# A change to a kernel

A Trainium2 kernel in raw Bass. Each change is traced through the code before it is run; then its result is given, and at the end why.

## The inputs

From the reference program:

~~~python
D_MODEL = 1024
BATCH = 1
SEQ = 512
DEPTH = 2
HEAD_DIM = 64
EPS = 1e-6
NEG = -1e30
A_HEADS = 8
A_PATTERNS = ((128, 1), (512, 4), (2048, 16))
A_BLOCK = 128
B_HEADS = 4
B_VDIM = 2 * HEAD_DIM
Q_BLOCK = 128
ATT_IN = 3 * A_HEADS * HEAD_DIM + 2 * (2 * B_HEADS * HEAD_DIM) + B_HEADS * B_VDIM
ATT_OUT = A_HEADS * HEAD_DIM + B_HEADS * B_VDIM
C_CHUNK = 128
C_GROUPS = 8
C_WIDTH = 2 * D_MODEL
C_GROUP_DIM = C_WIDTH // C_GROUPS
PEER_HEADS = 8
PEER_NKEYS = 128
PEER_EXPERTS = PEER_NKEYS * PEER_NKEYS
PEER_TOPK = 16
PEER_DKEY = 256
PEER_TOKEN_BLOCK = 128
kernel_name = 'hybrid_dilated_diff_sgu_peer'
_drawn_inputs = setup_inputs
def setup_inputs(seed: int = 0) -> dict:
    key = jax.random.key(seed)
    keys = list(jax.random.split(key, 32))
    ne = (DEPTH + 1) // 2
    no = DEPTH // 2
    def nrm(shape, scale):
        return jax.random.normal(keys.pop(), shape, jnp.float32) * scale
    def gain(shape):
        return 1.0 + nrm(shape, 0.02)
    return {
        'x': nrm((BATCH, SEQ, D_MODEL), 1.0),
        'attn_norm_g': gain((ne, D_MODEL)),
        'attn_w_in': nrm((ne, D_MODEL, ATT_IN), D_MODEL ** -0.5),
        'a_q_gain': gain((ne, HEAD_DIM)),
        'a_k_gain': gain((ne, HEAD_DIM)),
        'b_q_gain': gain((ne, 2, HEAD_DIM)),
        'b_k_gain': gain((ne, 2, HEAD_DIM)),
        'lam_q1': nrm((ne, HEAD_DIM), 0.1),
        'lam_k1': nrm((ne, HEAD_DIM), 0.1),
        'lam_q2': nrm((ne, HEAD_DIM), 0.1),
        'lam_k2': nrm((ne, HEAD_DIM), 0.1),
        'b_sub_gain': gain((ne, B_VDIM)),
        'attn_w_out': nrm((ne, ATT_OUT, D_MODEL), ATT_OUT ** -0.5),
        'sgu_norm_g': gain((no, D_MODEL)),
        'sgu_w_in': nrm((no, D_MODEL, 2 * C_WIDTH), D_MODEL ** -0.5),
        'sgu_v_gain': gain((no, C_WIDTH)),
        'sgu_w_spatial': nrm((no, C_GROUPS, C_CHUNK, C_CHUNK), 0.5 * C_CHUNK ** -0.5),
        'sgu_b_spatial': 1.0 + nrm((no, C_GROUPS, C_CHUNK), 0.1),
        'sgu_w_out': nrm((no, C_WIDTH, D_MODEL), C_WIDTH ** -0.5),
        'ffn_norm_g': gain((DEPTH, D_MODEL)),
        'peer_w_query': nrm((DEPTH, D_MODEL, PEER_HEADS * PEER_DKEY), D_MODEL ** -0.5),
        'peer_sub_keys': nrm((DEPTH, PEER_HEADS, 2, PEER_NKEYS, PEER_DKEY // 2), (PEER_DKEY // 2) ** -0.5),
        'peer_down': nrm((DEPTH, PEER_EXPERTS, D_MODEL), D_MODEL ** -0.5),
        'peer_up': nrm((DEPTH, PEER_EXPERTS, D_MODEL), PEER_HEADS ** -0.5),
    }
def setup_inputs(seed=0):
    import zlib
    import numpy as np
    out = dict(_drawn_inputs(seed))
    spreads = {}
    factors = {'a_q_gain': 4.673, 'a_k_gain': 4.399, 'sgu_norm_g': 3.098, 'sgu_v_gain': 6.929}
    for name, (base, spread) in spreads.items():
        noise = np.random.default_rng([zlib.crc32(name.encode()), seed]).standard_normal(out[name].shape)
        drawn = base * np.exp(spread * noise) if base else spread * noise
        out[name] = __import__('jax').numpy.asarray(drawn.astype(out[name].dtype))
    for name, factor in factors.items():
        out[name] = (out[name] * factor).astype(out[name].dtype)
    return out
~~~

## The kernel

This version passes the check below. Parts that the changes do not touch are left out, as marked.

~~~python
from contextlib import ExitStack
import concourse.bass as bass
from concourse import mybir
F32 = mybir.dt.float32
F32R = mybir.dt.float32r
U32 = mybir.dt.uint32
ALU = mybir.AluOpType
ACT = mybir.ActivationFunctionType
AX = mybir.AxisListType
P = 128
T = 512
TT = T // P
D = 1024
DC = D // P
EPS = 1e-6
# ... lines 16 to 20 left out
HEADS_A = 8
HEADS_B = 4
DH = 64
# ... lines 24 to 33 left out
ATT_QK, ATT_V, ATT_OUT = 16, 8, 8
# ... lines 35 to 37 left out
N_PEER = [ATT_QK + ATT_V + ATT_OUT, 0]
# ... lines 39 to 41 left out
G_ATT, G_FFN, G_SGU, G_V, G_QK, G_SUB = 0, 8, 24, 32, 48, 64
# ... lines 43 to 58 left out
def build(nc, weight_tiles, down0, down1, up0, up1, x_t, gains, key_t, masks, consts, lam_in, ws_t, b_sp, out_t):
    hid_dram = nc.dram_tensor("hid_scratch", [GROUPS, P, GROUP * TD], F32, kind="Internal").ap()
    gate_dram = nc.dram_tensor("gate_scratch", [GROUPS, P, GATE_BLOCKS, GROUP * GBLOCK], F32, kind="Internal").ap()
    down_rows, up_rows = [down0, down1], [up0, up1]
    with ExitStack() as ctx:
        def sb(name, shape, dt=F32):
            return ctx.enter_context(nc.sbuf_tensor(name, shape, dt))
        def sem(name):
            return ctx.enter_context(nc.semaphore(name))
        xt = sb("residual", [P, DC, T])
        raw = sb("raw_ring", [P, RING, TILE])
        wh = sb("weights_hi", [P, WRING, TILE], F32R)
        wl = sb("weights_lo", [P, WRING, TILE], F32R)
        rows = sb("gathered_rows", [P, 2, TILE])
        oph = sb("operand_hi", [P, 2, DC, T], F32R)
        opl = sb("operand_lo", [P, 2, DC, T], F32R)
        arena = sb("arena", [P, 16384])
        side = sb("side", [P, 2048])
# ... lines 77 to 83 stand in the diff
        sq = arena[:, 12288:13312].rearrange("p (b t) -> p b t", b=2)
        nrm = arena[:, 13824:15872].rearrange("p (b t) -> p b t", b=NORM_RING)
        sq_sum = arena[:, 15872:16384]
        raw_loaded = [sem(f"raw_loaded{b}") for b in range(RING)]
        hi_split, lo_pool, lo_dve, tiles_done = sem("hi_split"), sem("lo_pool"), sem("lo_dve"), sem("tiles_done")
        down_gathered = [sem(f"down_gathered{b}") for b in range(DOWN_RING)]
        up_gathered = [sem(f"up_gathered{b}") for b in range(UP_RING)]
        consts_loaded, masks_loaded = sem("consts_loaded"), sem("masks_loaded")
        x_loaded = [sem(f"x_loaded{b}") for b in range(2)]
        out_stored = sem("out_stored")
        class Sems:
            pass
        NORM = {"squared": DC, "summed": DC - 2, "totalled": 1, "mean": 1, "root": 1, "inverse": 1, "scaled": DC, "hi": DC, "lo_even": DC // 2, "lo_odd": DC // 2, "spread": 1}
        (n_squared, n_summed, n_totalled, n_mean, n_root, n_inverse, n_scaled, n_hi, n_lo_even, n_lo_odd, n_spread) = (
            sem("norm_" + k) for k in NORM)
# ... lines 99 to 114 left out
        def peer_sems(tag):
            s = Sems()
            s.keys_loaded, s.q_copied, s.scored, s.score_copied = (sem(tag + k) for k in ("_keys_loaded", "_q_copied", "_scored", "_score_copied"))
            s.dve, s.top_shifted, s.top_exp, s.routed = (sem(tag + k) for k in ("_dve", "_top_shifted", "_top_exp", "_routed"))
            s.turned, s.turn_copied, s.equals, s.g_scaled, s.experts = (
                sem(tag + k) for k in ("_turned", "_turn_copied", "_equals", "_g_scaled", "_experts"))
            s.gelu_done, s.onehots, s.gate_made, s.gate_copied = (sem(tag + k) for k in ("_gelu_done", "_onehots", "_gate_made", "_gate_copied"))
            s.dotted, s.hid_g, s.w_made, s.w_turned, s.w_copied, s.z_cleared, s.z_ready = (
                sem(tag + k) for k in ("_dotted", "_hid_g", "_w_made", "_w_turned", "_w_copied", "_z_cleared", "_z_ready"))
            s.quads, s.acc_copied, s.acc_turned, s.rows_added = (sem(tag + k) for k in ("_quads", "_acc_copied", "_acc_turned", "_rows_added"))
            s.hid_stored = [sem(f"{tag}_hid_stored{b}") for b in range(2)]
            s.gate_stored = [sem(f"{tag}_gate_stored{b}") for b in range(2)]
            s.group_loaded = [sem(f"{tag}_group_loaded{b}") for b in range(2)]
            s.gated, s.gated_hi, s.gated_lo, s.added = (sem(tag + k) for k in ("_gated", "_gated_hi", "_gated_lo", "_added"))
            return s
        peer = peer_sems("peer")
# ... lines 131 to 136 stand in the diff
            sem("mix_" + k) for k in ("sq", "sum", "mean", "root", "inv", "out_made", "spread", "scaled", "hi", "lo", "added"))
        (g_ws_loaded, g_ws, g_v, g_vsq, g_vs, g_vroot, g_vscaled, g_u, g_gate, g_tmp, g_y, y_hi, y_lo, g_added) = (
            sem("sgu_" + k) for k in ("ws_loaded", "ws", "v", "vsq", "vs", "vroot", "vscaled", "u", "gate", "tmp", "y", "hi", "lo", "added"))
        block = ctx.enter_context(nc.Block())
        def wait_lo(eng, n):
            eng.wait_ge(lo_dve if LO_ON_DVE[n] else lo_pool, LO_COUNT[n])
        def load_tile(sp, n):
            if n >= RING:
                wait_lo(sp, n - RING)
            sp.dma_start(raw[:, n % RING, :], weight_tiles[n]).then_inc(raw_loaded[n % RING], 16)
        def split_hi(act, n):
            if n >= WRING:
                act.wait_ge(tiles_done, n - WRING + 1)
            act.wait_ge(raw_loaded[n % RING], n // RING * 16 + 16)
            act.copy(wh[:, n % WRING, :], raw[:, n % RING, :]).then_inc(hi_split, 1)
# ... lines 152 to 161 left out
        def normed_step(pe, n, out, s):
# ... lines 163 to 171 left out
            last.then_inc(tiles_done, 1)
        def columns_step(pe, n, out, x_hi, x_lo, start=True, stop=True, ready=None):
# ... lines 174 to 182 left out
            last.then_inc(tiles_done, 1)
        def rows_step(pe, n, banks, kt):
# ... lines 185 to 194 left out
            last.then_inc(tiles_done, 1)
# ... lines 196 to 200 left out
        def norm_square(act, s, c):
            if c >= 3:
                act.wait_ge(s.summed, s.was["summed"] + c - 2)
            act.activation(sq[:, c % 2, :] if c else sq_sum, xt[:, c, :], ACT.Square).then_inc(s.squared, 1)
        def norm_hi(act, s):
            act.wait_ge(s.mean, s.was["mean"] + 1)
            act.activation(root, root, ACT.Sqrt).then_inc(s.root, 1)
# ... lines 208 to 210 left out
        def norm_sum(pool, s, c):
# ... lines 212 to 214 left out
            pool.tensor_tensor(sq_sum, sq_sum, sq[:, c % 2, :], ALU.add).then_inc(s.summed, 1)
# ... lines 216 to 224 left out
        def norm_spread(pe, s):
            pe.wait_ge(s.inverse, s.was["inverse"] + 1)
            for tt in range(TT):
                last = pe.matmul(ps[:, 7, tt * P:(tt + 1) * P], root[:, tt:tt + 1].to_broadcast([P, P]), ident, start=True, stop=True)
            last.then_inc(s.spread, 1)
        def norm_dve(dve, s, col):
            dve.wait_ge(s.totalled, s.was["totalled"] + 1)
            dve.tensor_scalar(root, ps[:, 7, 0:TT], 1.0 / D, EPS, ALU.mult, ALU.add).then_inc(s.mean, 1)
            dve.wait_ge(s.root, s.was["root"] + 1)
            dve.reciprocal(root, root).then_inc(s.inverse, 1)
# ... lines 235 to 238 left out
            for c in range(DC):
                if c >= NORM_RING:
                    wait_norm_lo(dve, s, c - NORM_RING)
                dve.scalar_tensor_tensor(out=nrm[:, c % NORM_RING, :], in0=xt[:, c, :], scalar=gain[:, col + c:col + c + 1], in1=ps[:, 7, :],
                                         op0=ALU.mult, op1=ALU.mult).then_inc(s.scaled, 1)
                if c and c % 2 == 0:
                    odd_lo(c - 1)
            odd_lo(DC - 1)
        def norm_pool(pool, s):
            for c in range(0, DC, 2):
                pool.wait_ge(s.hi, s.was["hi"] + c + 1)
                pool.tensor_tensor(opl[:, 0, c, :], nrm[:, c % NORM_RING, :], oph[:, 0, c, :].bitcast(F32), ALU.subtract).then_inc(s.lo_even, 1)
        qk = arena[:, 0:8192].rearrange("p (s t) -> p s t", s=16)
        vn = arena[:, 8192:12288].rearrange("p (t v) -> p t v", t=TT)
        masked = arena[:, 12288:13312].rearrange("p (b t) -> p b t", b=2)
        expd = arena[:, 13312:14336].rearrange("p (b t) -> p b t", b=2)
        wts = arena[:, 14336:15360].rearrange("p (b t) -> p b t", b=2)
        turned = arena[:, 15360:16384].rearrange("p (b t) -> p b t", b=2)
        mask = side[:, 0:1024].rearrange("p (b t) -> p b t", b=2)
        hd_sq = side[:, 1024:1536]
        hd_rs = side[:, 1536:2048]
        nmax, den, rden = small[:, 0:2], small[:, 2:6], small[:, 20:24]
# ... lines 261 to 266 stand in the diff
        jobs += [("B", h, qt, [32 + 8 * h + 2 * qt, 33 + 8 * h + 2 * qt]) for h in range(HEADS_B) for qt in range(TT)]
        N_UNITS, N_JOBS = len(units), len(jobs)
        N_PAIRS, PAIRS_A = N_UNITS // 2, HEADS_A // 2 * TT
        job_of = [j for j, job in enumerate(jobs) for _ in job[3]]
        V_BANKS = ((4, 6, 7, 0), (1, 2, 3, 5))
        MIXED = 8
        HALF = DC // 2
        QK_A = ATT_QK // 2
        T_V, T_QKB, T_OUT = QK_A, QK_A + ATT_V, ATT_QK + ATT_V
        GROUP_AT = [PAIRS_A + 5 + k for k in range(DC)]
        LAST = N_PAIRS + 7
        def jobs_of(p):
            return [2 * p, 2 * p + 1] if p < PAIRS_A else [2 * PAIRS_A + p - PAIRS_A]
        def qk_chunk(k):
            return k if k < QK_A else QK_A + (k - QK_A) // 2 + (k % 2) * HEADS_B
# ... lines 282 to 288 stand in the diff
            return 4 * c + 6
        def exps(u):
            return (expd if u % 4 < 2 else pair)[:, u % 2, :]
        def b_squares(h):
            return hd_sq if h % 2 == 0 else hd_rs
        def b_roots_of(h):
            return b_roots[:, TT * h:TT * h + TT]
        def mixed(c):
            return qk[:, c if c < 4 else 4 + c, :]
        def attention_sp(sp):
            for n in range(ATT_QK + ATT_V + ATT_OUT):
                load_tile(sp, N_ATT + n)
                if n == RING - 1:
                    sp.dma_start(mask, masks).then_inc(masks_loaded, 16)
        def attention_act(act):
# ... lines 304 to 306 left out
                norm_square(act, an, c)
            for n in range(AHEAD):
                split_hi(act, n)
            norm_hi(act, an)
            act.wait_ge(a_mm, 1)
            act.activation(lam_e, ps[:, 6, 0:2], ACT.Exp).then_inc(a_small, 1)
            def qk_square(k):
                act.wait_ge(tiles_done, qk_tile(k) + 1)
                if k:
                    act.wait_ge(a_summed, k)
                act.activation(hd_sq, ps[:, qk_bank(k), :], ACT.Square).then_inc(a_squared, 1)
            def qk_root(k):
                act.wait_ge(a_mean, k + 1)
                act.activation(hd_rs, hd_rs, ACT.Sqrt).then_inc(a_root, 1)
            for k in range(QK_A):
                ahead_hi(act, N_ATT + k)
                qk_square(k)
                qk_root(k)
            for s in range(ATT_V):
                ahead_hi(act, N_ATT + T_V + s)
                if s % 4 == 3:
                    act.wait_ge(tiles_done, N_ATT + T_V + s + 1)
                    for tt in range(TT):
                        act.copy(vn[:, tt, (s // 4) * 512:(s // 4 + 1) * 512], ps[:, V_BANKS[s // 4][tt], :]).then_inc(v_copied, 1)
            def exp(u):
                kind, h, qt, m = units[u]
                w = (qt + 1) * P
                act.wait_ge(s_masked, u + 1)
                if u >= 4:
                    act.wait_ge(s_weights, job_of[u - 4] + 1)
                act.activation(exps(u)[:, 0:w], masked[:, u % 2, 0:w], ACT.Exp, bias=nmax[:, u % 2:u % 2 + 1], scale=-1.0,
                               accum_out=den[:, u % 4:u % 4 + 1]).then_inc(s_exp, 1)
            def turn_copy(j):
                kind, h, qt, us = jobs[j]
                w = (qt + 1) * P
                act.wait_ge(s_turned, j + 1)
                if j >= 2:
                    act.wait_ge(s_pv, j - 1)
                act.copy(turned[:, j % 2, 0:w], ps[:, 2 + j % 2, 0:w]).then_inc(s_turn_copied, 1)
            def mixed_hi(c):
                if c < 4:
                    act.wait_ge(s_pv_used, c + 1)
                else:
                    act.wait_ge(m_scaled, c - 3)
                act.copy(oph[:, 1, c, :], mixed(c)).then_inc(m_hi, 1)
            for p in range(LAST):
                if p < PAIRS_A and p % 2 == 0:
                    ahead_hi(act, N_ATT + T_QKB + p // 2)
                if p in GROUP_AT[::2]:
                    ahead_hi(act, N_ATT + T_OUT + GROUP_AT.index(p) // 2)
                if p == N_PAIRS + 1:
                    ahead_hi(act, N_ATT + T_OUT + 4)
# ... lines 359 to 371 stand in the diff
                for h in range(HEADS_B):
                    if p == taken_at(4 + h) + 1:
                        act.wait_ge(s_pv_used, 4 + h + 1)
                        if h >= 2:
                            act.wait_ge(b_sum, h - 1)
                        act.activation(b_squares(h), mixed(4 + h), ACT.Square).then_inc(b_sq, 1)
                    if p == taken_at(4 + h) + 2:
                        act.wait_ge(b_mean, h + 1)
                        act.activation(b_roots_of(h), b_roots_of(h), ACT.Sqrt).then_inc(b_root, 1)
                    if p == taken_at(4 + h) + 4:
                        mixed_hi(4 + h)
            for t in range(4):
                if t:
                    ahead_hi(act, N_ATT + T_OUT + 4 + t)
                    for c in (2 * t - 2, 2 * t - 1):
# ... lines 387 to 390 left out
        def attention_pool(pool):
# ... lines 392 to 401 left out
            for p in range(LAST):
                if p < PAIRS_A and p % 2 == 0:
                    ahead_lo(pool, N_ATT + T_QKB + p // 2)
                if p in GROUP_AT[::2]:
                    ahead_lo(pool, N_ATT + T_OUT + GROUP_AT.index(p) // 2)
                if p == N_PAIRS + 1:
# ... lines 408 to 420 left out
        def attention_pe(pe):
# ... lines 422 to 425 left out
            pe.matmul(ps[:, 6, 0:2], ones[0:DH, :], lam_ab, start=True, stop=True).then_inc(a_mm, 1)
            def head_sums(k):
                pe.wait_ge(a_squared, k + 1)
                if k:
                    pe.wait_ge(a_mean, k)
                pe.matmul(ps[:, 5, :], block_ones, hd_sq, start=True, stop=True).then_inc(a_summed, 1)
            for k in range(QK_A):
                if k >= 4:
                    pe.wait_ge(a_qk, k - 3)
                if k == 0:
                    normed_step(pe, N_ATT, ps[:, 0, :], an)
                else:
                    columns_step(pe, N_ATT + k, ps[:, qk_bank(k), :], oph[:, 0], opl[:, 0])
                if k:
                    head_sums(k - 1)
            for s in range(ATT_V):
                if s == 0:
                    pe.wait_ge(a_qk, QK_A - 3)
                if s == 1:
                    head_sums(QK_A - 1)
                if s == 4:
                    pe.wait_ge(a_qk, QK_A)
                rows_step(pe, N_ATT + T_V + s, V_BANKS[s // 4], s % 4)
            def half_step(n, out, base, w0, chunks, start, stop):
                b = n % WRING
                for i in range(HALF):
                    w = w0 + i * P
                    w_hi, w_lo = wh[:, b, w:w + P], wl[:, b, w:w + P]
                    x_hi, x_lo = oph[:, base, chunks + i, :], opl[:, base, chunks + i, :]
                    if base == 1:
                        pe.wait_ge(m_lo, chunks + i + 1)
                    pe.matmul(out, w_hi, x_hi, start=start and i == 0, stop=False)
                    pe.matmul(out, w_hi, x_lo, start=False, stop=False)
                    last = pe.matmul(out, w_lo, x_hi, start=False, stop=stop and i == HALF - 1)
                return last
# ... lines 461 to 471 stand in the diff
                    wait_lo(pe, n)
                half_step(n, ps[:, bank, :], 1, k % 2 * 512, k // DC * HALF, True, True).then_inc(out_made if k % 2 == 0 else tiles_done, 1)
            def scores(p):
                for u in (2 * p, 2 * p + 1):
                    kind, h, qt, m = units[u]
                    if u < 2:
                        pe.wait_ge(v_copied, TT if u == 0 else 2 * TT)
                    else:
                        pe.wait_ge(s_masked, u - 1)
                    if kind == "B" and qt == 0:
                        pe.wait_ge(a_qk, QK_A + 2 * h + 2)
                for u in (2 * p, 2 * p + 1):
                    kind, h, qt, m = units[u]
                    cq, ck, lo = (h // 2, 4 + h // 2, h % 2 * DH) if kind == "A" else (8 + h, 12 + h, m * DH)
                    pe.matmul(ps[:, u % 2, 0:(qt + 1) * P], qk[lo:lo + DH, cq, qt * P:(qt + 1) * P], qk[lo:lo + DH, ck, 0:(qt + 1) * P],
                              start=True, stop=True).then_inc(s_made, 1)
            def turn(j):
                kind, h, qt, us = jobs[j]
                pe.wait_ge(s_weights, j + 1)
                if j >= 2:
                    pe.wait_ge(s_turn_copied, j - 1)
                for kt in range(qt + 1):
                    last = pe.transpose(ps[:, 2 + j % 2, kt * P:(kt + 1) * P], wts[:, j % 2, kt * P:(kt + 1) * P], ident)
                last.then_inc(s_turned, 1)
            def values(p):
                js = jobs_of(p)
                kind, h, qt, us = jobs[js[0]]
                c = h // 2 if kind == "A" else 4 + h
                pe.wait_ge(s_turn_copied, js[-1] + 1)
                if qt == 0:
# ... lines 502 to 508 stand in the diff
                    for j in js:
                        kind, h, qt, us = jobs[j]
                        lo, n, v0 = (h % 2 * DH, DH, h * DH) if kind == "A" else (0, P, 512 + h * P)
                        step = pe.matmul(ps[lo:lo + n, pv_bank(c), qt * P:(qt + 1) * P], vn[:, kt, v0:v0 + n],
                                         turned[:, j % 2, kt * P:(kt + 1) * P], start=kt == 0, stop=kt == qt)
                        if kt == qt:
# ... lines 515 to 533 stand in the diff
                if 2 <= p <= N_PAIRS + 1:
                    values(p - 2)
                for h in range(HEADS_B):
                    if p == taken_at(4 + h) + 2:
# ... lines 538 to 543 stand in the diff
                    if p == taken_at(4 + h) + 3:
                        pe.wait_ge(b_inv, h + 1)
                        for tt in range(TT):
                            last = pe.matmul(ps[:, 7, tt * P:(tt + 1) * P], b_roots_of(h)[:, tt:tt + 1].to_broadcast([P, P]), ident,
                                             start=True, stop=True)
                        last.then_inc(b_spread, 1)
            for k in range(DC):
                if k == 0:
                    pe.wait_ge(s_turn_copied, N_JOBS)
                    pe.wait_ge(s_masked, N_UNITS)
                if k >= 4:
                    pe.wait_ge(att_added, DC + k - 3)
                out_group(DC + k, k % 4)
        def attention_dve(dve):
            dve.wait_ge(consts_loaded, 16 * 3)
            dve.tensor_tensor(lam_ab[:, 0:1], lam_sb[:, 0:1], lam_sb[:, 1:2], ALU.mult).then_inc(a_lam, 1)
            dve.tensor_tensor(lam_ab[:, 1:2], lam_sb[:, 2:3], lam_sb[:, 3:4], ALU.mult).then_inc(a_lam, 1)
            for c0 in (0, 8):
                dve.tensor_scalar(gain[:, G_QK + c0:G_QK + c0 + 4], gain[:, G_QK + c0:G_QK + c0 + 4], DH ** -0.5, None,
                                  ALU.mult).then_inc(a_lam, 1)
            dve.tensor_scalar(sub_gain, gain[:, G_SUB:G_SUB + 1], 1.0 - LAMBDA_INIT, None, ALU.mult).then_inc(a_lam, 1)
# ... lines 565 to 568 left out
            dve.tensor_scalar(neg_lam, neg_lam, -LAMBDA_INIT, None, ALU.add).then_inc(a_lam, 1)
            def qk_mean(k):
                dve.wait_ge(a_summed, k + 1)
                if k:
                    dve.wait_ge(a_qk, k)
                dve.tensor_scalar(hd_rs, ps[:, 5, :], 1.0 / DH, EPS, ALU.mult, ALU.add).then_inc(a_mean, 1)
            def qk_scale(k):
                s = qk_chunk(k)
                dve.wait_ge(a_root, k + 1)
                dve.reciprocal(hd_rs, hd_rs).then_inc(a_inv, 1)
                dve.wait_ge(a_inv, k + 1)
                dve.scalar_tensor_tensor(out=qk[:, s, :], in0=ps[:, qk_bank(k), :], scalar=gain[:, G_QK + s:G_QK + s + 1], in1=hd_rs,
                                         op0=ALU.mult, op1=ALU.mult).then_inc(a_qk, 1)
            for k in range(QK_A):
                qk_mean(k)
                qk_scale(k)
            dve.wait_ge(a_lam, 7)
            dve.wait_ge(masks_loaded, 16)
            def mask_unit(u):
# ... lines 588 to 592 left out
                dve.tensor_tensor_reduce(out=masked[:, u % 2, 0:w], in0=ps[:, u % 2, 0:w],
                                         in1=mask[:, 0 if kind == "A" else 1, T - w:T],
                                         scale=-1.0, scalar=3.0e38, op0=ALU.add, op1=ALU.min,
# ... lines 596 to 599 left out
            def weights(j):
# ... lines 601 to 603 left out
                if j >= 2:
                    dve.wait_ge(s_weights, j - 1)
                a, n = us[0] % 4, len(us)
                dve.reciprocal(rden[:, a:a + n], den[:, a:a + n]).then_inc(s_den, 1)
                dve.wait_ge(s_den, j + 1)
                if j >= 2:
                    dve.wait_ge(s_turned, j - 1)
                if kind == "A":
                    dve.tensor_scalar(wts[:, j % 2, 0:w], exps(a)[:, 0:w], rden[:, a:a + 1], None, ALU.mult).then_inc(s_weights, 1)
                    return
                dve.tensor_scalar(wts[:, j % 2, 0:w], exps(a)[:, 0:w], rden[:, a:a + 1], None, ALU.mult)
                b = us[1] % 4
                if j > 32:
                    dve.wait_ge(s_weights, j)
                dve.tensor_tensor(lam_r, rden[:, b:b + 1], neg_lam, ALU.mult).then_inc(a_lam, 1)
# ... lines 619 to 624 stand in the diff
                else:
                    dve.wait_ge(tiles_done, N_ATT + T_OUT + k // 2 + 1)
# ... lines 627 to 634 stand in the diff
                for c in range(MIXED):
                    if p == taken_at(c):
                        take_chunk(c)
# ... lines 638 to 647 stand in the diff
                        dve.tensor_scalar(b_roots_of(h), ps[:, 7, 0:TT], 1.0 / P, EPS, ALU.mult, ALU.add).then_inc(b_mean, 1)
                    if p == taken_at(4 + h) + 3:
                        dve.wait_ge(b_root, h + 1)
                        dve.reciprocal(b_roots_of(h), b_roots_of(h)).then_inc(b_inv, 1)
                    if p == taken_at(4 + h) + 4:
                        dve.wait_ge(b_spread, h + 1)
                        dve.scalar_tensor_tensor(out=mixed(4 + h), in0=mixed(4 + h), scalar=sub_gain, in1=ps[:, 7, :],
                                                 op0=ALU.mult, op1=ALU.mult).then_inc(m_scaled, 1)
            for k in range(DC):
                add_group(DC + k, k % 4)
        hbuf = arena[:, 0:3072].rearrange("p (s t) -> p s t", s=8)
        cand = arena[:, 6144:8192].rearrange("p (h a b) -> p h a b", h=PH, a=TOPK)
        cand_f = arena[:, 6144:8192].rearrange("p (h c) -> p h c", h=PH)
        keys = arena[:, 3072:5120].rearrange("p (s k) -> p s k", s=2 * PH)
# ... lines 662 to 695 left out
        iota8 = ps[:, 4, 0:KEYS][:, None, :].to_broadcast([P, 8, KEYS])
        def gate_ps(u):
            return ps[:, 2 + u % 2, :].rearrange("p (t j) -> p t j", j=KEYS)
        def of_tokens(q, t0):
            return columns_t[:, q, t0:t0 + 8][:, :, None].to_broadcast([P, 8, KEYS])
# ... lines 701 to 737 left out
        def peer_sp(sp, layer):
# ... lines 739 to 767 left out
            for h in range(PDOWN):
# ... lines 769 to 773 left out
                if h in HID_AT:
                    if h == HID_AT[0]:
                        sp.wait_ge(s.gate_stored[0], was["gate_stored"] + 16 * (GATE_BLOCKS // 2))
                    load_hid(0, HID_AT.index(h))
                if h in GATE_AT:
                    if h == GATE_AT[0]:
                        sp.wait_ge(s.gate_stored[1], was["gate_stored"] + 16 * (GATE_BLOCKS // 2))
                    load_gate(0, GATE_AT.index(h))
# ... lines 782 to 795 left out
        def peer_act(act, layer):
# ... lines 797 to 803 left out
            for m in range(PQ):
                ahead_hi(act, n0 + m)
                act.wait_ge(tiles_done, n0 + m + 1)
# ... lines 807 to 809 left out
            def gated_hi(g, j):
                if j == 0 and g >= 1:
                    act.wait_ge(tiles_done, n0 + PQ + PDOWN + 8 * (g - 1))
# ... lines 813 to 827 left out
            for h in range(PDOWN):
# ... lines 829 to 840 left out
                act.wait_ge(tiles_done, n0 + PQ + h + 1)
# ... lines 842 to 914 left out
        def peer_pe(pe, layer):
# ... lines 916 to 918 left out
            def scores(hp):
                pe.wait_ge(s.q_copied, was["q_copied"] + hp + 1)
                if hp >= 2:
                    pe.wait_ge(s.score_copied, was["score_copied"] + hp - 1)
                for tt in range(TT):
                    last = pe.matmul(ps[:, (4, 7)[hp % 2], tt * KEYS:(tt + 1) * KEYS], pair[:, hp % 2, tt * P:(tt + 1) * P], keys[:, hp, :],
                                     start=True, stop=True)
                last.then_inc(s.scored, 1)
            for m in range(PQ):
# ... lines 928 to 933 left out
                if m == 1:
                    for c in range(DC):
                        out = x_rows[:, c * P:(c + 1) * P]
                        pe.matmul(out, oph[:, 0, c, 0:G].bitcast(F32), ident, start=True, stop=False)
                        pe.matmul(out, opl[:, 0, c, 0:G].bitcast(F32), ident, start=False, stop=True)
                    pe.wait_ge(s.keys_loaded, was["keys_loaded"] + 16)
                if m:
                    scores(m - 1)
            scores(PQ - 1)
# ... lines 943 to 955 left out
            for h in range(PDOWN):
# ... lines 957 to 961 left out
                if h == TURN_TILE:
                    pe.wait_ge(s.routed, was["routed"] + 2)
                    for q, src in enumerate((e1, e2, g_all.rearrange("p t h k -> p t (h k)"))):
                        for tt in range(1, TT):
                            pe.transpose(ps[:, 2 + q, (tt - 1) * P:tt * P], src[:, tt, :], ident)
                    pe.transpose(ps[:, 4, TD:T], experts_f, ident).then_inc(s.turned, 1)
# ... lines 968 to 972 left out
            def rows_up(q):
# ... lines 974 to 977 left out
                if q == 0:
                    for d in range(2):
                        pe.matmul(acc[:, d, :], zeroed[:, 1, 0:1].to_broadcast([P, P]), ring[6][:, d * 512:(d + 1) * 512],
# ... lines 981 to 988 left out
            for v in range(PUP):
# ... lines 990 to 994 left out
                if v == W_TILE + 3:
                    pe.wait_ge(s.w_made, was["w_made"] + 1)
                    pe.transpose(ps[:, 4, 0:P], hid_g, ident).then_inc(s.w_turned, 1)
                for q in quads_at(v):
                    rows_up(q)
                if v == QUAD_TILE[-1] + 3:
                    pe.wait_ge(s.acc_copied, was["acc_copied"] + 1)
                    for c in range(DC):
                        turn = pe.transpose(ps[:, (7, 4)[c // 4], c % 4 * P:(c % 4 + 1) * P], pair[:, c // 4, c % 4 * P:(c % 4 + 1) * P], ident)
                        if c % 4 == 3:
                            turn.then_inc(s.acc_turned, 1)
        def peer_dve(dve, layer):
# ... lines 1007 to 1017 left out
            def dot():
# ... lines 1019 to 1022 left out
                dve.tensor_tensor_reduce(out=row, in0=row, in1=x_rows, scale=1.0, scalar=0.0, op0=ALU.mult, op1=ALU.add,
                                         accum_out=hid_g[:, k:k + 1]).then_inc(s.dotted, 1)
            i16 = iota[:, None, None, 0:TOPK].to_broadcast([P, PH, TOPK, TOPK])
# ... lines 1026 to 1028 left out
            def route(tt, between):
# ... lines 1030 to 1051 left out
                link(dve.tensor_tensor(cand, first_keys[:, :, 0, :, None].to_broadcast([P, PH, TOPK, TOPK]),
                                       first_keys[:, :, 1, None, :].to_broadcast([P, PH, TOPK, TOPK]), ALU.add))
# ... lines 1054 to 1080 left out
                for half, (rank, dst) in enumerate(((caf, e1), (cbf, e2))):
                    link(dve.tensor_tensor(picked, rank[:, :, :, None].to_broadcast([P, PH, TOPK, TOPK]), i16, ALU.is_equal))
                    between()
                    link(dve.tensor_tensor(picked, picked.bitcast(F32), tif2[:, :, half, None, :].to_broadcast([P, PH, TOPK, TOPK]), ALU.mult))
                    between()
                    link(dve.tensor_reduce(dst[:, tt, :].rearrange("p (h k) -> p h k", h=PH), picked.bitcast(F32), AX.X, ALU.add))
# ... lines 1087 to 1092 left out
            link(dve.scalar_tensor_tensor(out=experts_f, in0=e1[:, 0, :], scalar=float(KEYS), in1=e2[:, 0, :], op0=ALU.mult, op1=ALU.add))
# ... lines 1094 to 1096 left out
            for tt in range(TT):
                last = dve.tensor_tensor(g_all[:, tt], top[:, tt], top[:, tt, :, 0:1].to_broadcast([P, PH, TOPK]), ALU.subtract)
            last.then_inc(s.top_shifted, 1)
            dve.wait_ge(s.top_exp, was["top_exp"] + 1)
            link(dve.tensor_reduce(gsum, g_all, AX.X, ALU.add))
            link(dve.reciprocal(gsum, gsum))
            dve.tensor_tensor(g_own.rearrange("p (h k) -> p h k", h=PH), g_all[:, 0],
                              gsum[:, 0, :, None].to_broadcast([P, PH, TOPK]), ALU.mult).then_inc(s.routed, 1)
            for tt in range(1, TT):
                last = dve.tensor_tensor(g_all[:, tt], g_all[:, tt], gsum[:, tt, :, None].to_broadcast([P, PH, TOPK]), ALU.mult)
# ... lines 1107 to 1122 left out
            def gate_slice(g, j):
# ... lines 1124 to 1127 left out
                dve.tensor_tensor(hid_in[b][:, j, :].rearrange("p (n t) -> p n t", n=GATE_BLOCKS),
                                  hid_in[b][:, j, :].rearrange("p (n t) -> p n t", n=GATE_BLOCKS), gate_in[:, b, :, j, :],
                                  ALU.mult).then_inc(s.gated, 1)
# ... lines 1131 to 1140 left out
            for v in range(PUP):
# ... lines 1142 to 1144 left out
                if v == W_TILE + 1:
                    dve.wait_ge(s.hid_g, was["hid_g"] + 1)
                    dve.tensor_tensor(hid_g, hid_g, g_own, ALU.mult).then_inc(s.w_made, 1)
                if v == QUAD_TILE[-1] + 5:
                    for half in range(2):
                        dve.wait_ge(s.acc_turned, was["acc_turned"] + half + 1)
                        dve.tensor_tensor(xt[:, 4 * half:4 * half + 4, 0:G], xt[:, 4 * half:4 * half + 4, 0:G],
                                          ps[:, (7, 4)[half], :].rearrange("p (c t) -> p c t", c=4), ALU.add).then_inc(s.rows_added, 1)
                if g + 1 < GROUPS:
                    gate_slice(g + 1, k)
                dve.wait_ge(tiles_done, u0 + v + 1)
                dve.tensor_tensor(xt[:, k, G:T], xt[:, k, G:T], ps[:, v % 4, 0:TD], ALU.add).then_inc(s.added, 1)
# ... lines 1157 to 1165 left out
        vss = small[:, 32:48].rearrange("p (t b) -> p t b", t=TT)
        vrs = small[:, 48:52]
        def sgu_sp(sp):
# ... lines 1169 to 1173 left out
            sp.dma_start(bsp.rearrange("p g t -> p (g t)"), b_sp.to_broadcast([P, GRP * P])).then_inc(g_ws_loaded, 16)
            for k in range(RING, SGU_V + SGU_U + SGU_OUT):
                load_tile(sp, N_SGU + k)
        def sgu_act(act):
# ... lines 1178 to 1180 left out
            for s in range(SGU_V):
                ahead_hi(act, N_SGU + s)
                if s % 4 == 3:
                    b = s // 4
                    act.wait_ge(tiles_done, N_SGU + s + 1)
                    for tt in range(TT):
                        act.activation(sv[:, tt, b * 512:(b + 1) * 512], ps[:, b % 2 * 4 + tt, :], ACT.Gelu_apprx_tanh).then_inc(g_v, 1)
            def y_split(c):
                if c == DC:
                    act.wait_ge(tiles_done, N_SGU + SGU_V + SGU_U)
                act.wait_ge(g_y, c + 1)
                act.copy(oph[:, y_buf(c), c % DC, :], pair[:, c % 2, :]).then_inc(y_hi, 1)
            for s in range(SGU_U):
                ahead_hi(act, N_SGU + SGU_V + s)
                act.wait_ge(tiles_done, N_SGU + SGU_V + s + 1)
                act.activation(su[:, s, :], ps[:, s % 4, :], ACT.Gelu_apprx_tanh).then_inc(g_u, 1)
                if s == 4:
                    act.wait_ge(g_vs, 2)
                    act.activation(vrs, vrs, ACT.Sqrt).then_inc(g_vroot, 1)
# ... lines 1200 to 1278 left out
        def sgu_dve(dve):
            norm_dve(dve, sn, G_SGU)
            for b in range(4):
                for tt in range(TT):
# ... lines 1283 to 1286 left out
                    dve.tensor_tensor_reduce(out=pair[:, 0, :], in0=v, in1=v, scale=1.0, scalar=0.0, op0=ALU.mult, op1=ALU.add,
                                             accum_out=vss[:, tt, b:b + 1]).then_inc(g_vsq, 1)
            dve.wait_ge(g_vsq, 4 * TT)
            dve.tensor_reduce(vrs, vss, AX.X, ALU.add).then_inc(g_vs, 1)
            dve.wait_ge(g_vs, 1)
            dve.tensor_scalar(vrs, vrs, 1.0 / (CH * P), EPS, ALU.mult, ALU.add).then_inc(g_vs, 1)
            dve.wait_ge(g_vroot, 1)
            dve.reciprocal(vrs, vrs).then_inc(g_vs, 1)
            dve.wait_ge(g_vs, 3)
            for tt in range(TT):
                dve.tensor_scalar(sv[:, tt, :], sv[:, tt, :], vrs[:, tt:tt + 1], None, ALU.mult).then_inc(g_vscaled, 1)
            for c in range(CH):
# ... lines 1299 to 1302 left out
                dve.scalar_tensor_tensor(out=pair[:, c % 2, :].rearrange("p (n t) -> p n t", n=TT),
                                         in0=ps[:, 4 + c % 4, :].rearrange("p (n t) -> p n t", n=TT),
                                         scalar=gain[:, G_V + c:G_V + c + 1],
                                         in1=bsp[:, c // 2, None, :].to_broadcast([P, TT, P]), op0=ALU.mult, op1=ALU.add).then_inc(g_tmp, 1)
                dve.wait_ge(g_tmp, c + 1)
                dve.tensor_tensor(pair[:, c % 2, :], pair[:, c % 2, :], su[:, c, :], ALU.mult).then_inc(g_y, 1)
            for o in range(DC):
                dve.wait_ge(tiles_done, N_SGU + SGU_V + SGU_U + o // 4 * 8 + 4 + o % 4 + 1)
                dve.tensor_tensor(xt[:, o, :], xt[:, o, :], ps[:, o % 7, :], ALU.add).then_inc(g_added, 1)
        @block.sync
        def _(sp):
# ... lines 1314 to 1316 left out
            sp.dma_start(gain[:, :], gains).then_inc(consts_loaded, 16)
# ... lines 1318 to 1419 left out
~~~

## The check

Each version is built for the chip and then run in the instruction-level simulator with its race detector on. The run must end, and the outputs must be finite and agree with the reference within bounds. A version can fail by a data race, a semaphore race, a deadlock, NaN or inf, wrong values, a read of memory that it has not written, or a refusal by the build. The simulator fills memory that was never written with NaN and refuses most reads of bytes that still belong to an earlier tile.

## Change 1, to the kernel above

~~~diff
--- before.py
+++ after.py
@@ -77,7 +77,7 @@
         pair = sb("pair", [P, 2, T])
         cst = sb("constants", [P, 4, P])
         gain = sb("gain_columns", [P, N_GAIN])
-        small = sb("small", [P, 96])
+        small = sb("small", [P, 128])
         root = small[:, 56:60]
         ident, ones, block_ones, iota = cst[:, 0, :], cst[:, 1, :], cst[:, 2, :], cst[:, 3, :]
         ps = ctx.enter_context(nc.psum_tensor("banks", [P, 8, 512], F32))
@@ -131,6 +131,7 @@
         WAS = [{k: layer * total for k, total in PEER.items()} for layer in range(2)]
         (a_squared, a_summed, a_mean, a_root, a_inv, a_qk, v_copied, a_small, a_lam, a_mm) = (
             sem("att_" + k) for k in ("squared", "summed", "mean", "root", "inverse", "qk", "v_copied", "small", "lam", "lam_mm"))
+        qk_raw, qk_spread = sem("att_qk_raw"), sem("att_qk_spread")
         (s_made, s_masked, s_exp, s_den, s_weights, s_turned, s_turn_copied, s_pv, s_pv_used) = (
             sem("core_" + k) for k in ("scores", "masked", "exp", "den", "weights", "turned", "turn_copied", "pv", "pv_used"))
         (b_sq, b_sum, b_mean, b_root, b_inv, out_made, b_spread, m_scaled, m_hi, m_lo, att_added) = (
@@ -261,6 +262,7 @@
         lam_sb, lam_ab, neg_lam, lam_e = small[0:DH, 8:12], small[0:DH, 12:14], small[:, 14:15], small[:, 16:18]
         lam_r, sub_gain = small[:, 18:19], small[:, 19:20]
         b_roots = small[:, 64:80]
+        pair_roots = small[:, 96:128]
         units = [("A", 2 * c + m, qt, 0) for c in range(HEADS_A // 2) for qt in range(TT) for m in range(2)]
         units += [("B", h, qt, m) for h in range(HEADS_B) for qt in range(TT) for m in range(2)]
         jobs = [("A", h, qt, [u]) for u, (kind, h, qt, m) in enumerate(units) if kind == "A"]
@@ -282,7 +284,9 @@
         def qk_tile(k):
             return N_ATT + (k if k < QK_A else T_QKB + k - QK_A)
         def qk_bank(k):
-            return k % 4 if k < QK_A else 6 + k % 2
+            return k % 4 if k < QK_A else 6
+        def batch_step(b):
+            return 8 * b + 9
         def pv_bank(c):
             return 4 if c < 4 else 4 + (c + 1) % 2
         def taken_at(c):
@@ -359,13 +363,15 @@
                 if p < N_PAIRS:
                     exp(2 * p)
                     exp(2 * p + 1)
+                if p < PAIRS_A and p % 2 == 1:
+                    qk_square(QK_A + p // 2)
                 if 1 <= p <= N_PAIRS:
                     for j in jobs_of(p - 1):
                         turn_copy(j)
-                if p < PAIRS_A and p % 2 == 1:
-                    qk_square(QK_A + p // 2)
-                if 2 <= p <= PAIRS_A and p % 2 == 0:
-                    qk_root(QK_A + p // 2 - 1)
+                for b in range(2):
+                    if p == batch_step(b):
+                        act.wait_ge(a_mean, QK_A + b + 1)
+                        act.activation(pair_roots, pair_roots, ACT.Sqrt).then_inc(a_root, 1)
                 for c in range(4):
                     if p == taken_at(c) + 1:
                         mixed_hi(c)
@@ -461,11 +467,35 @@
             def qk_half(k, half):
                 n = qk_tile(k)
                 if half == 0:
-                    pe.wait_ge(a_qk, k - 1)
+                    if k > QK_A:
+                        pe.wait_ge(qk_raw, k - QK_A)
+                        pe.wait_ge(a_squared, k)
                     wait_lo(pe, n)
                 last = half_step(n, ps[:, qk_bank(k), :], 0, half * 512, half * HALF, half == 0, half == 1)
                 if half == 1:
                     last.then_inc(tiles_done, 1)
+            def pair_sums(k):
+                i = k - QK_A
+                pe.wait_ge(a_squared, k + 1)
+                if i == 0:
+                    pe.wait_ge(a_mean, QK_A)
+                if i == 4:
+                    pe.wait_ge(a_mean, QK_A + 1)
+                for tt in range(TT):
+                    c0 = i % 4 * 8 + 2 * tt
+                    last = pe.matmul(ps[:, 5, c0:c0 + 2], hd_sq[:, tt * P:(tt + 1) * P], block_ones[:, 0:P:DH], start=True, stop=True)
+                last.then_inc(a_summed, 1)
+            def pair_spread(k):
+                i = k - QK_A
+                pe.wait_ge(a_inv, QK_A + i // 4 + 1)
+                if i:
+                    pe.wait_ge(a_qk, k)
+                for tt in range(TT):
+                    for m in range(2):
+                        c0 = i % 4 * 8 + 2 * tt + m
+                        last = pe.matmul(ps[m * DH:(m + 1) * DH, 7, tt * P:(tt + 1) * P], pair_roots[:, c0:c0 + 1].to_broadcast([P, DH]), ident,
+                                         start=True, stop=True)
+                last.then_inc(qk_spread, 1)
             def out_group(k, bank):
                 n = N_ATT + T_OUT + k // 2
                 if k % 2 == 0:
@@ -502,7 +532,7 @@
                     if 1 <= c < 4:
                         pe.wait_ge(s_pv_used, c)
                     if c == 4:
-                        pe.wait_ge(a_mean, ATT_QK)
+                        pe.wait_ge(a_mean, QK_A + 2)
                     if c > 4:
                         pe.wait_ge(s_pv_used, c - 1)
                 for kt in range(qt + 1):
@@ -515,19 +545,22 @@
                             step.then_inc(s_pv, 1)
             scores(0)
             for p in range(LAST):
-                if p + 1 < N_PAIRS:
-                    scores(p + 1)
                 if p < PAIRS_A:
                     qk_half(QK_A + p // 2, p % 2)
                 if p in GROUP_AT:
                     k = GROUP_AT.index(p)
                     if k == 0:
-                        pe.wait_ge(a_qk, ATT_QK)
+                        pe.wait_ge(qk_raw, QK_A)
                     else:
                         pe.wait_ge(att_added, k)
                     out_group(k, 6)
+                if p + 1 < N_PAIRS:
+                    scores(p + 1)
                 if 2 <= p <= PAIRS_A and p % 2 == 0:
-                    head_sums(QK_A + p // 2 - 1)
+                    pair_sums(QK_A + p // 2 - 1)
+                for b in range(2):
+                    if 0 <= p - batch_step(b) - 2 < 4:
+                        pair_spread(QK_A + 4 * b + p - batch_step(b) - 2)
                 if 1 <= p <= N_PAIRS:
                     for j in jobs_of(p - 1):
                         turn(j)
@@ -538,6 +571,8 @@
                         pe.wait_ge(b_sq, h + 1)
                         if h:
                             pe.wait_ge(m_scaled, h)
+                        else:
+                            pe.wait_ge(a_qk, ATT_QK)
                         for tt in range(TT):
                             last = pe.matmul(ps[:, 7, tt:tt + 1], b_squares(h)[:, tt * P:(tt + 1) * P], ones[:, 0:1], start=True, stop=True)
                         last.then_inc(b_sum, 1)
@@ -619,6 +654,15 @@
                 dve.wait_ge(a_lam, 8 + j - 32)
                 dve.scalar_tensor_tensor(out=wts[:, j % 2, 0:w], in0=exps(b)[:, 0:w], scalar=lam_r, in1=wts[:, j % 2, 0:w],
                                          op0=ALU.mult, op1=ALU.add).then_inc(s_weights, 1)
+            def take_raw(k):
+                s = qk_chunk(k)
+                dve.wait_ge(tiles_done, qk_tile(k) + 1)
+                dve.tensor_scalar(qk[:, s, :], ps[:, qk_bank(k), :], gain[:, G_QK + s:G_QK + s + 1], None, ALU.mult).then_inc(qk_raw, 1)
+            def scale_raw(k):
+                s = qk_chunk(k)
+                dve.wait_ge(qk_spread, k - QK_A + 1)
+                dve.wait_ge(qk_raw, k - QK_A + 1)
+                dve.tensor_tensor(qk[:, s, :], qk[:, s, :], ps[:, 7, :], ALU.mult).then_inc(a_qk, 1)
             def add_group(k, bank):
                 if k % 2 == 0:
                     dve.wait_ge(out_made, k // 2 + 1)
@@ -627,8 +671,6 @@
                 o = k % DC
                 dve.tensor_tensor(xt[:, o, :], xt[:, o, :], ps[:, bank, :], ALU.add).then_inc(att_added, 1)
             for p in range(LAST):
-                if p - 1 in GROUP_AT:
-                    add_group(GROUP_AT.index(p - 1), 6)
                 if p < N_PAIRS:
                     mask_unit(2 * p)
                     mask_unit(2 * p + 1)
@@ -638,10 +680,19 @@
                 if 1 <= p <= N_PAIRS:
                     for j in jobs_of(p - 1):
                         weights(j)
-                if 2 <= p <= PAIRS_A and p % 2 == 0:
-                    qk_mean(QK_A + p // 2 - 1)
-                if 3 <= p <= PAIRS_A + 1 and p % 2 == 1:
-                    qk_scale(QK_A + (p - 3) // 2)
+                if p in GROUP_AT:
+                    add_group(GROUP_AT.index(p), 6)
+                if p < PAIRS_A and p % 2 == 1:
+                    take_raw(QK_A + p // 2)
+                for b in range(2):
+                    if p == batch_step(b):
+                        dve.wait_ge(a_summed, QK_A + 4 * b + 4)
+                        dve.tensor_scalar(pair_roots, ps[:, 5, 0:32], 1.0 / DH, EPS, ALU.mult, ALU.add).then_inc(a_mean, 1)
+                    if p == batch_step(b) + 1:
+                        dve.wait_ge(a_root, QK_A + b + 1)
+                        dve.reciprocal(pair_roots, pair_roots).then_inc(a_inv, 1)
+                    if 0 <= p - batch_step(b) - 2 < 4:
+                        scale_raw(QK_A + 4 * b + p - batch_step(b) - 2)
                 for h in range(HEADS_B):
                     if p == taken_at(4 + h) + 2:
                         dve.wait_ge(b_sum, h + 1)
~~~

### Trace

1. The hunks in order.
 - `small` grows from 96 to 128 columns.
 - New semaphores `qk_raw`, `qk_spread`.
 - `pair_roots = small[:, 96:128]`.
 - `qk_bank(k)` for k ≥ 8 becomes bank 6 always; `batch_step(b)` gives 9 and 17.
 - ACT: `qk_square` moves ahead of the `turn_copy` loop; eight `qk_root` calls become two Sqrt on `pair_roots`.
 - PE: `qk_half` waits change; `pair_sums` (bank 5, columns 0..31) and `pair_spread` (bank 7) are new; the c == 4 wait becomes `a_mean` ≥ 10; the first `out_group` waits `qk_raw` ≥ 8; `scores(p + 1)` moves behind `qk_half`/`out_group`; the h = 0 sum waits `a_qk` ≥ 16.
 - DVE: `take_raw`, `scale_raw` are new; `add_group` moves to the same p, after `weights`; mean and reciprocal come in two batches.

2. Constants. QK_A = 8, PAIRS_A = 16, jobs A = 32, jobs B = 16, N_UNITS = 64, N_PAIRS = 32. GROUP_AT = 21..28, LAST = 39. `taken_at(c)` ends in `return 4 * c + 6`, with lines before it not printed; for c ≥ 4 that gives 22, 26, 30, 34 if they do not override it. Growth of `small` is 128 bytes a partition. `small[:, 96:128]` lies beyond the old width, so no older name reaches it.

3. `pair_sums` operands. The stationary operand is `hd_sq[:, tt*P:(tt+1)*P]`, 128×128; the moving operand is `block_ones[:, 0:P:DH]`, two columns, 0 and 64. Output is [128 tokens, 2], fp32 in PSUM. For i = 7, tt = 3: c0 = 24 + 6 = 30, so 30:32, inside 32 columns. Each matmul has start=True, clearing bank 5's bits but not its data, and none accumulates; earlier columns survive. If block_ones is block-diagonal by 64, its columns 0 and 64 sum the two heads.

4. `pair_spread`: stationary is `pair_roots[:, c0:c0+1]` broadcast to [128, 64], moving `ident`, output 64 partitions from 0 or 64, 128 columns. out[j, t] = root[t], the right spread. Output start 64 with M = 64 is a legal column tile. The m = 0 and m = 1 matmuls hit different quadrants of bank 7; the start clears do not matter because nothing accumulates. `ident` is F32, as in `norm_spread`.

5. Bank 6, PE order. At p, `qk_half(8+p//2, p%2)`. For k = 8 half 0 the old wait `a_qk ≥ 7` is gone. Who last used bank 6? V_BANKS: second set (1,2,3,5), first set (4,6,7,0), copied by ACT under `v_copied`. `scores(0)`, earlier in PE order, waits `v_copied` ≥ 4 for u = 0 and ≥ 8 for u = 1, so all V banks are drained first. The lambda read at bank 6 precedes on ACT. Closed.

6. Bank 6, k = 9 at p = 2: PE waits `qk_raw ≥ 1` and `a_squared ≥ 9`. `qk_square(8)` is the ninth increment of a_squared, `take_raw(8)` the first of qk_raw. Both readers are done. But ACT's read and DVE's read of the same bank: both wait `tiles_done ≥ qk_tile(8)+1` and nothing else. ACT `qk_square(8)` reads `ps[:, 6, :]`; DVE `take_raw(8)` reads `ps[:, 6, :]`. The PSUM page of the Trainium skill reports ScalarE-read with VectorE-read on one bank × quadrant as a collision on 20 of 20 executes. Does anything order them? At p = 1 ACT runs exp(2), exp(3), then qk_square(8), then turn_copy for jobs 0, 1. DVE runs mask_unit(2), (3), weights(0), weights(1), then take_raw(8). weights(j) depends on exp of that job, j ≤ 1, units 0 and 1. These are ACT p = 0 exps, before qk_square(8). So no chain makes take_raw(8) follow qk_square(8).

7. Could the reverse exist, square behind take_raw? ACT qk_square(8) waits `tiles_done` and `a_summed ≥ 8`, which PE raised in head_sums(7). No qk_raw wait in `qk_square`. So the two reads are unordered, unless a chain exists through another engine. DVE's weights(0), (1) at p = 1 wait `s_exp`, `s_weights` ≥ j−1, `s_turned` ≥ j−1; for j = 0, 1 the last do not apply. ACT's exp(2) and exp(3) wait `s_masked` ≥ 3 and 4 from DVE p = 1, but that orders DVE mask before ACT square only. No order.

8. What did the former code do? qk_square read the bank under tiles_done; qk_scale read it after `a_root ≥ k+1`, which ACT raised in qk_root, queued after the square and depending on a_mean and a_summed. So the old reads were strictly chained square → sum → mean → root → scale. The change drops that chain for the B chunks: the moved take_raw is tied to tiles_done alone.

9. A middle trip, p = 9, k = 12. ACT: exp(18), exp(19), qk_square(12), turn_copy(16), (17). DVE: masks 18, 19, weights(16), (17), take_raw(12). weights(17) waits s_turned ≥ 16, i.e. turn(15). turn(15) on PE is in p = 8 and waits s_turn_copied ≥ 14, turn_copy(13), ACT p = 7. That precedes qk_square(12). Still no order. The timing is close too: both are released by `tiles_done`, since PE's qk_half(12, 1) at p = 9 runs early.

10. Does the simulator's detector count two reads? The check speaks of a race detector, and whether it treats read-read on a PSUM bank as a conflict is not printed. Other code gives evidence: at `norm_dve`, bank 7 is read by DVE alone. In `sgu`, `sv` reads on ACT use other banks than DVE's; `mask_unit` reads banks 0/1 on DVE, while ACT reads 2/3. In add_group, bank 6 has DVE alone. The peer parts are partly unseen. So no printed line of the passing version reads one bank from two engines unordered.

11. Bank 7. scale_raw reads bank 7 after `qk_spread ≥ i+1`; pair_spread for i ≥ 1 waits `a_qk ≥ k`, the previous scale. Both ends run at p = 11..14 and 19..22. V use of bank 7 is over. h = 0 at p = taken_at(4)+2 = 24 waits `a_qk ≥ 16`. Closed.

12. Bank 5. `pv_bank(4)` = 4 + 5%2 = 5, `pv_bank(5)` = 4. pair_sums(8) waits a_mean ≥ 8, the DVE read of head_sums(7). pair_sums(12) at p = 10 waits a_mean ≥ 9, the batch-0 mean, DVE p = 9. Batch 0 needs a_summed ≥ 12: pair_sums(11) at PE p = 8. Closed. c = 4 waits a_mean ≥ 10. Closed. hd_sq: qk_square(k) waits a_summed ≥ k. Closed. The second batch mean at p = 17 needs a_summed ≥ 16, pair_sums(15) at p = 16. pair_roots overwrite by batch 1 needs PE's spreads of batch 0 done: DVE itself waited qk_spread ≥ 4 in scale_raw(11) at p = 14. Closed.

13. When are B chunks needed? `scores(16)` runs at PE p = 15, kind B, h = 0, and waits a_qk ≥ 10: chunks k = 8, 9, scaled at DVE p = 11, 12. h = 1: a_qk ≥ 12 at scores(20), p = 19, DVE p = 14. h = 2: ≥ 14 at scores(24), PE p = 23; scaled at p = 19, 20. h = 3: ≥ 16 at p = 27; scaled by 22. No deadlock.

14. Deadlock elsewhere: PE p = 2 waits qk_raw ≥ 1 before scores(3). DVE p = 1's take_raw(8) follows masks 2, 3 (scores(1), PE p = 0) and weights(0), (1), which need exp only. Fine. At p = 22 PE waits att_added ≥ 1, DVE p = 21's add_group, whose later-in-order predecessors are weights at p = 21, needing turns of p = 20 and scores(21) at PE p = 20. Fine. out_group's first wait, qk_raw ≥ 8: DVE p = 15. The square of k = 15 at ACT p = 15 is covered by pair_sums(15), earlier in PE order, which waits a_squared ≥ 16.

15. Values. q, k are scaled by gain, then by the spread root: same product as before. The gain prescale is ordered by `dve.wait_ge(a_lam, 7)` before the loop.

16. Weighing. Everything except bank 6 closes: waits, counts and values fit. What remains is ACT Square and DVE `take_raw` reading bank 6, both released by `tiles_done`, with no semaphore between them in any of eight trips. It holds in every schedule where the two run close together, and a detector sees the missing order. The reservation is whether it counts two reads in one PSUM bank. The forecast is a data race, a PSUM bank conflict, met first at k = 8.

Verdict before the run: it fails with a data race (chance of passing: 30 in 100).

### Result

The version failed with a data race.

~~~text
PsumBankConflict: PSUM bank conflict (core 0): Activation READ(banks) and the earlier DVE READ(banks) both use PSUM bank 6, partitions 0-31, and nothing orders them: the earlier instruction is DVE instruction #58 and engine Activation is only synchronized with DVE instructions through #53.
Prior Instruction I-29884 : DVE TensorScalarPtr wait:S[tiles_done]>=17 out=[dt.float32@arena_set+4096:[[16384, 128], [1, 512]]] in=[dt.float32@banks_set+3072:[[4096, 128], [1, 512]], dt.float32@gain_columns_set+56:[[65, 128], [1, 1]]] op0=AluOpType.mult reverse0=False op1=AluOpType.bypass reverse1=False apply_transpose=False is_tensor_scalar_addr=False is_scalar_tensor_tensor=False is_tensor_tensor_scan=False negate_second_output=False  update:S[att_qk_raw]++1
Current Instruction I-1987 : ACT Activation wait:S[att_summed]>=8 out=[dt.float32@side_set+1024:[[2048, 128], [1, 512]]] in=[dt.float32@banks_set+3072:[[4096, 128], [1, 512]], 0, 1, 0] func=ActivationFunctionType.Square  update:S[att_squared]++1
~~~

## Trying a fix

Steps 6 to 8 found this: DVE #58 is `take_raw(8)`, released by `tiles_done` alone, and the Activation Square is `qk_square(8)`; both read bank 6. `take_raw` needs `a_squared` ≥ k + 1, since ACT squares before its `turn_copy` calls and needs no later DVE work.

~~~diff
--- before.py
+++ after.py
@@ -657,4 +657,5 @@
             def take_raw(k):
                 s = qk_chunk(k)
+                dve.wait_ge(a_squared, k + 1)
                 dve.wait_ge(tiles_done, qk_tile(k) + 1)
                 dve.tensor_scalar(qk[:, s, :], ps[:, qk_bank(k), :], gain[:, G_QK + s:G_QK + s + 1], None, ALU.mult).then_inc(qk_raw, 1)
~~~

Each `qk_square(k)` is increment k + 1 of `a_squared`, so all eight reads by DVE follow ACT's read. The new risk is a cycle: square k at trip p needs that trip's masks, issued earlier by DVE, and `a_summed` ≥ k, raised by PE at p - 1 from earlier means. None appears. The next square waits for the sum of this one, so the count is ordered. A fault hidden in left-out lines remains possible. Chance of passing: 85 in 100.

The patched version passed the check.

The run confirms that ordering the two bank-6 reads clears the reported conflict; the patched version was not run on a chip. The patch cures the fault and gives up only the freedom of `take_raw` to read before or during ACT's square. In the forecast, `a_summed` ≥ k "raised by PE at p - 1" is false for k = 8: `head_sums(QK_A - 1)` raises it before the trip loop. A `qk_raw` wait on ACT would set the reverse order.

## Why change 1 failed

Two engines on one PSUM bank and quadrant must be ordered, reads included; the message and the Trainium skill's PSUM page give the rule. In the page's measurements the colliding readers mostly got wrong data, so overlapping reads can spoil results on a chip (this kernel: not run). Before change 1, the wait on `a_root` in `qk_scale` kept the second reader behind the square.

The trace in hindsight. Steps 6 to 8 decided it, with the right pair and chunk k = 8.

Step 6 is false in "both wait `tiles_done ≥ qk_tile(8)+1` and nothing else": `qk_square(8)` also waits `a_summed` ≥ 8, as step 7 and the message show.

Step 14 is false in "needing turns of p = 20": at DVE p = 21 the job is 36, whose printed wait is `s_turned` ≥ 35, so `turn(34)`, on PE at p = 19.

Step 10 is false in that ACT's `sv` reads in `sgu` use other banks than DVE's: `ps[:, b % 2 * 4 + tt, :]` covers banks 0 to 7, and DVE reads `ps[:, 4 + c % 4, :]`, banks 4 to 7. Its doubt, whether two reads count, is settled by READ against READ in the message.

Step 2 is false in "lines before it not printed": the diff's hunk ends with `def taken_at(c):`, line 288, and `return 4 * c + 6` is the next line, so the function is 4c + 6 for every c and the values it gave are right.

To carry over. When a change lets two engines access one PSUM bank and quadrant, reads included, check for a semaphore, or a chain of semaphores through other engines, that orders the two accesses; sharing the producer's wait does not order them.
